# A change to a kernel

A Trainium2 kernel in Tile. Each change is traced through the code before it is run; then its result is given, and at the end why.

## The inputs

From the reference program:

~~~python
D_MODEL = 1024
BATCH = 1
SEQ = 512
DEPTH = 1
DEC_BATCH = 8
DEC_SEQ = 8
PAST_LEN = 256
PAGE_SIZE = 128
H_A = 8
HD_A = 64
W_A = H_A * HD_A
DECAY_LORA = 64
AAA_LORA = 64
GATE_LORA = 128
RWKV_SPLITS = [W_A, 2 * W_A, 3 * W_A, 3 * W_A + DECAY_LORA, 3 * W_A + DECAY_LORA + AAA_LORA]
RWKV_COLS = 3 * W_A + DECAY_LORA + AAA_LORA + GATE_LORA
H_B = 4
HD_B = 64
W_B = H_B * 2 * HD_B
DIFF_COLS = 3 * W_B
GATE_COLS = 2 * D_MODEL
N_COLS = RWKV_COLS + DIFF_COLS + GATE_COLS
D_FF = 4 * D_MODEL
Q_BLOCK = 128
NORM_EPS = 1e-6
GN_EPS = 64e-5
SUBLN_EPS = 1e-5
NEG = -1e30
kernel_name = "rwkv7_diffattn_gated_hybrid_step"
~~~

The reference program's inputs, by name, type and shape:

~~~text
x_prompt: float32 [1, 512, 1024]
x_sample: float32 [8, 8, 1024]
cache_k: float32 [1, 20, 128, 4, 128]
cache_v: float32 [1, 20, 128, 4, 128]
state_rwkv: float32 [1, 8, 8, 64, 64]
state_shift: float32 [1, 8, 1024]
page_table: int32 [8, 2]
w_in: float32 [1, 1024, 5376]
mu_shift: float32 [1, 1792]
w0: float32 [1, 512]
w2: float32 [1, 64, 512]
a0: float32 [1, 512]
a2: float32 [1, 64, 512]
g2: float32 [1, 128, 512]
k_k: float32 [1, 512]
k_a: float32 [1, 512]
r_k: float32 [1, 8, 64]
ln_x_w: float32 [1, 512]
ln_x_b: float32 [1, 512]
lam_q1: float32 [1, 64]
lam_k1: float32 [1, 64]
lam_q2: float32 [1, 64]
lam_k2: float32 [1, 64]
subln_g: float32 [1, 128]
w_br_a: float32 [1, 512, 1024]
w_br_b: float32 [1, 512, 1024]
w_out: float32 [1, 1024, 1024]
g_mix: float32 [1, 1024]
g_ffn: float32 [1, 1024]
w_up: float32 [1, 1024, 4096]
w_down: float32 [1, 4096, 1024]
g_final: float32 [1024]
~~~

## The kernel

This version passes the check below. Parts that the changes do not touch are left out, as marked.

~~~python
import math
from contextlib import ExitStack, contextmanager, nullcontext
import concourse.bass as bass
import concourse.tile as tile
from concourse import mybir
from concourse._compat import with_exitstack
F32 = mybir.dt.float32
F32R = mybir.dt.float32r
I32 = mybir.dt.int32
AF = mybir.ActivationFunctionType
ALU = mybir.AluOpType
AX = mybir.AxisListType
P = 128
D = 1024
KT = D // P
NPR = 512
NB = 8
NS = 64
NT = NPR + NS
NX = NT + NB
HA = 8
HB = 4
DFF = 4096
NCH = 9
KAPPA = 0.5 * math.exp(-0.5)
HALF = ((0, 288), (288, 288))
HALFX = ((0, 288), (288, 296))
V_MU, V_W0, V_A0, V_KK, V_KA, V_RK, V_LW, V_LB, V_GM, V_GF, V_GO, V_SUB, V_END = (
    0, 14, 18, 22, 26, 30, 34, 38, 42, 50, 58, 66, 67)
C_ID, C_OB, C_M, C_MS, C_LM, C_I32, C_HS, C_SEL, C_MB, C_CM, C_END = (
    0, 128, 256, 384, 512, 672, 704, 706, 738, 746, 748)
@with_exitstack
def tile_hybrid_step(ctx, tc, xT, xsT, ktab, vtab, s0T, ptab, w_in, vecs, w2a2, g2, lamv,
# ... lines 34 to 36 left out
    PE, VE, AE, GE = nc.tensor, nc.vector, nc.scalar, nc.gpsimd
    PS = bass.MemoryType.PSUM
    def pool(name, bufs=1, stack=ctx, **kw):
        return stack.enter_context(tc.tile_pool(name=name, bufs=bufs, **kw))
    def f32(ap):
        return ap.bitcast(F32)
    ring = {"job": 0}
    def act(out, in_, func=AF.Copy, **kw):
        ring["act"] = AE.activation(out=out, in_=in_, func=func, **kw)
    def tt(out, a, b, op, eng=None):
        ins = (eng or VE).tensor_tensor(out=out, in0=a, in1=b, op=op)
        if eng is None:
            ring["tt"] = ins
    def stt(out, a, s, b, op0, op1):
        VE.scalar_tensor_tensor(out=out, in0=a, scalar=s, in1=b, op0=op0, op1=op1)
    def ts(out, a, s1, op0, s2=None, op1=ALU.bypass, eng=None):
        (eng or VE).tensor_scalar(out=out, in0=a, scalar1=s1, scalar2=s2, op0=op0, op1=op1)
    def mm(out, lhsT, rhs, start=True, stop=True):
        ring["mm"] = PE.matmul(out=out, lhsT=lhsT, rhs=rhs, start=start, stop=stop)
        return ring["mm"]
    def tr(out, in_, idn):
        ring["mm"] = PE.transpose(out=out, in_=in_, identity=idn)
    def bc(ap, shape):
        return ap.broadcast_to(shape)
    FEED, LATE, FILL = -1000000, 500000, 1000000
    @contextmanager
    def prio(at):
        was, tc.cur_priority = tc.cur_priority, at
        yield
        tc.cur_priority = was
    MUL, ADD, SUB, MAX = ALU.mult, ALU.add, ALU.subtract, ALU.max
# ... lines 68 to 72 left out
    stat = pool("stat", 2)
    def bank(name):
        return psw.tile([P, 512], F32, tag="w", name=name)
    def tbank(name):
        return psc.tile([P, 512], F32, tag="t", name=name)
    def cbank(i, name):
        return (psy if i else psc).tile([P, 512], F32, tag=f"c{i}", name=name)
    vec = const.tile([P, V_END], F32, name="vec")
    nc.scalar.dma_start(out=vec, in_=vecs)
    c = const.tile([P, C_END], F32, name="cst_sb")
    nc.scalar.dma_start(out=c, in_=cst)
    ident = c[:, C_ID:C_ID + P]
    onesblk = c[:, C_OB:C_OB + P]
    ones1 = const.tile([P, 1], F32, name="ones1")
    VE.memset(ones1, 1.0)
    onesD = const.tile([P, 1], F32, name="onesD")
    VE.memset(onesD, 1.0 / D)
    warm = const.tile([P, 1], F32, name="warm")
    with prio(FEED - 1):
        act(warm, ones1)
    mhalf = const.tile([P, 20], F32, name="mhalf")
    GE.memset(mhalf, -0.5)
    onesP = const.tile([P, P], F32, name="onesP")
# ... lines 96 to 98 left out
        for _ in range(9):
            mm(up[:, :P], onesP, onesP)
    def v(i, n=1):
        return vec[:, i:i + n]
    def open_ring(stack, piece, bufs):
        ring.update(pool=pool(f"ring{piece}", bufs, stack=stack, reuse_waits="tile"), piece=piece)
    def load(src, kt, name):
        job = ring["job"] = ring["job"] + 1
        n = min(kt, ring["piece"])
        raws = []
        with prio(FEED + 1000 * job):
            for k0 in range(0, kt, n):
                raw = ring["pool"].tile([P, n, P], F32, tag="raw", name=f"raw_{name}_{k0}", bufs=3)
                ring["dma"] = nc.sync.dma_start(out=raw, in_=src[:, k0:k0 + n])
                raws.append(raw)
        return job, raws
    def stream(src, kt, xh, xl, spans, evac, name, raws=None, together=False, banks=None,
# ... lines 116 to 124 left out
        def halve(i):
            raw = raws[i]
            with prio(FEED + 1000 * job + 100 if banks is None else FEED + 1001 + 40 * i + job):
                if keep:
                    hi, lo = (t[:, i * n:(i + 1) * n] for t in keep)
                elif banks is None or i == 0:
                    hi = ring["pool"].tile([P, n, P], F32R, tag="hi", name=f"hi_{name}_{i}")
                    lo = ring["pool"].tile([P, n, P], F32R, tag="lo", name=f"lo_{name}_{i}")
                else:
                    hi, lo = (zp.tile([P, NT], F32R, tag=f"Pt{job - 1}", name=f"{half}_{name}_{i}", bufs=2)[
# ... lines 135 to 141 left out
        pss = banks or [psd.tile([P, 512], F32, tag="d", name=f"ps_{name}_{i}") for i in range(len(spans))]
        order = [(k, i) for i in range(len(spans)) for k in range(kt)]
        for k, i in sorted(order) if together else order:
# ... lines 145 to 153 left out
            if k == kt - 1:
                with prio(FEED + 1000 * job + 200 + 20 * i):
                    evac(ps[:, :w], t0, w)
    def finish(gen, at=None):
        n = 0
        if at is None:
            at = next(gen, None)
        while at is not None:
            with prio(FILL + at + n):
                at = next(gen, None)
            n += 1
    def dense(*args, **kw):
        finish(stream(*args, **kw))
    waiting = []
    def take(n):
        while waiting and n:
            if next(waiting[0], None) is None:
                waiting.pop(0)
            else:
                n -= 1
    def fill(n):
        with tc.issue_after(ring["mm"].ins):
            take(n)
    def settle(n):
        while len(waiting) > n:
            finish(waiting.pop(0))
    def colsum(out, src, sel, n):
        for t in range(5):
            m = min(P, NT - t * P)
            mm(out[:m, t * n:(t + 1) * n], src[:, t * P:t * P + m], sel)
    def rpow(dst, src, scale, eps):
        ts(dst, src, scale, MUL, eps, ADD)
        GE.tensor_tensor(out=dst, in0=dst, in1=mhalf[:dst.shape[0], :dst.shape[1]], op=ALU.pow)
    def spread(dst, r, name):
        for t in range(5):
            m = min(P, NT - t * P)
            pb = bank(f"pb_{name}_{t}")
            tr(pb[:, :m], bc(r[:m, t:t + 1], [m, P]), ident[:m, :m])
            act(dst[:, t * P:t * P + m], pb[:, :m])
# ... lines 193 to 197 left out
    xh = xp.tile([P, KT, NX], F32R, name="xh")
    xl = xp.tile([P, KT, NX], F32R, name="xl")
    rc = pool("rc", stack=ph1)
    R1 = rc.tile([P, NX], F32, name="R1")
    oa_d = tc.dram_tile([HB, P, NT], F32, name="oa_d")
# ... lines 203 to 207 left out
    with tc.tile_pool(name="xin", bufs=2, reuse_waits="tile") as xin:
        xt = [xin.tile([P, NT], F32, name=f"x{k}", bufs=1) for k in range(KT)]
        xs_ = xin.tile([P, KT, NB], F32, name="xs", bufs=1)
        acc = xin.tile([P, NT], F32, name="acc", bufs=1)
        with prio(FEED):
            nc.sync.dma_start(out=xt[0], in_=xT[:, 0])
        first = [(j + 1, []) for j in range(3)]
        for k in range(0, KT, 4):
            for j in range(3):
                with prio(FEED + 1000 + 10 * k + j):
                    name = f"raw_{'qkv'[j]}0_{k}"
                    if k == 0:
                        raw = ring["pool"].tile([P, 4, P], F32, tag="raw", name=name, bufs=3)
                    else:
                        raw = zw.tile([P, 1 + NX], F32, tag="z" if j else "tz", name=name,
                                      bufs=2 if j else 1)[:, :4 * P].rearrange("p (k w) -> p k w", k=4)
                    ring["dma"] = nc.sync.dma_start(out=raw, in_=w_in[14 + 4 * j][:, k:k + 4])
                    first[j][1].append(raw)
            with prio(FEED + 1005 + 10 * k):
                for i in range(max(k, 1), k + 4):
# ... lines 228 to 231 left out
        for k in range(KT):
            with prio(FEED + 1000 + 10 * k):
                act(xh[:, k, :NT], xt[k], scale=v(V_GM + k))
                stt(xl[:, k, :NT], xt[k], v(V_GM + k), f32(xh[:, k, :NT]), MUL, SUB)
        for k in range(KT):
            if k == 0:
                act(acc, xt[k], AF.Square)
            else:
                sq = xin.tile([P, NT], F32, name="sq")
                act(sq, xt[k], AF.Square)
                tt(acc, acc, sq, ADD)
        act(xh[:, :, NT:], xs_)
        tt(xl[:, :, NT:], xs_, f32(xh[:, :, NT:]), SUB)
        pst = tbank("pst1")
        with prio(FILL + 1155):
            colsum(pst, acc, ones1, 1)
    Pt = [None] * 14
    mu1 = rc.tile([P, 14], F32, name="mu1")
    ts(mu1, v(V_MU, 14), -1.0, MUL, 1.0, ADD, GE)
    hw0 = rc.tile([P, 8], F32, name="hw0")
    ts(hw0, v(V_W0, 8), 0.5, MUL, 0.0, ADD, GE)
    ka2 = rc.tile([P, 8], F32, name="ka2")
    ts(ka2[:, 0:4], v(V_KA, 4), 0.5, MUL, 0.0, ADD, GE)
    ts(ka2[:, 4:8], v(V_KA, 4), -0.5, MUL, 1.0, ADD, GE)
    wl = rc.tile([P, 512], F32, name="wl")
    al = rc.tile([P, 512], F32, name="al")
    GE.memset(wl[64:128], 0.0)
    GE.memset(al[0:64], 0.0)
    wg = rc.tile([P, 512], F32, name="wg")
    reset = rc.tile([P, NT], F32, name="reset")
    GE.memset(reset, 1.0)
    GE.memset(reset[:, 0:NPR:64], 0.0)
    GE.memset(reset[:, NPR::8], 0.0)
    attn = ExitStack()
    ap = pool("ap", stack=attn, reuse_waits="tile")
    qT = ap.tile([P, HB, NT], F32, name="qT")
    kT = ap.tile([P, HB, NT], F32, name="kT")
    vtok = ap.tile([P, 5, HB, P], F32, name="vtok")
    def ev_mul(dst):
        def f(ps, t0, n):
            tt(dst[:, t0:t0 + n], ps, R1[:, t0:t0 + n], MUL)
        return f
    def ev_late(dst):
        def f(ps, t0, n):
            act(dst[:, t0:t0 + n], ps)
        return f
    def heads(h, src, dst, name, banks=None):
        return stream(src, KT, xh, xl, HALF, (ev_mul if banks is None else ev_late)(dst), f"{name}{h}",
                      raws=first["qkv".index(name)] if banks else None, together=bool(banks), banks=banks)
    def qkv(h):
        vT = ap.tile([P, NT], F32, tag="vT", name=f"vT{h}", bufs=2)
# ... lines 283 to 286 left out
        else:
            two = lambda f: [f(0), f(1)]
            banks = (two(lambda i: psd.tile([P, 512], F32, tag="d", name=f"ps_q0_{i}")),
                     two(lambda i: bank(f"ps_k0_{i}")),
                     two(lambda i: cbank(i, f"ps_v0_{i}")))
            gens = [heads(h, *a, banks=b) for a, b in zip(three, banks)]
            at = 0
            for k in range(KT):
                for g in gens:
                    for _ in range(7 if k == 0 else 6):
                        with prio(FILL + 1000 + at):
                            next(g, None)
                        at += 1
            for g in gens:
                with prio(FILL + 1000 + at):
                    for _ in g:
                        pass
                at += 1
            r1 = stat.tile([P, 5], F32, tag="r", name="r1")
            sums = stat.tile([P, 5], F32, tag="s", name="s1")
            VE.memset(sums, 1.0)
            VE.tensor_copy(out=sums[:, 0:4], in_=pst[:, 0:4])
            VE.tensor_copy(out=sums[:64, 4:5], in_=pst[:64, 4:5])
            rpow(r1, sums, 1.0 / D, 1e-6)
            VE.memset(R1[:, NT:], 1.0)
            with prio(FILL + 4030):
                spread(R1, r1, "R1")
# ... lines 314 to 326 left out
    shs = ap.tile([P, KT, 9], F32, name="shs")
    for k in range(KT):
        x9 = stat.tile([P, 9], F32, tag="x9", name=f"x9_{k}")
# ... lines 330 to 334 left out
    bp = ap.tile([P, HB, 512], F32, name="bp")
    bs = ap.tile([P, 768], F32, name="bs")
    lv = ap.tile([64, 4], F32, name="lv")
    pti = ap.tile([1, 16], I32, name="pti")
# ... lines 339 to 346 left out
    def shifted(i):
        z = zw.tile([P, 1 + NX], F32, tag="z", name=f"Z{i}")
        GE.memset(z[:, 0:1], 0.0)
        def f(ps, t0, n):
            tt(z[:, 1 + t0:1 + t0 + n], ps, R1[:, t0:t0 + n], MUL)
        yield from stream(w_in[i], KT, xh, xl, HALFX, f, f"z{i}")
        tz = zw.tile([P, 1 + NX], F32, tag="tz", name=f"tz{i}", bufs=1)
        act(tz, z, scale=v(V_MU + i))
        p = zp.tile([P, NT], F32, tag=f"P{i}" if i >= 12 else f"Pt{i // 4}", name=f"P{i}", bufs=1 if i >= 12 else 2)
# ... lines 356 to 361 left out
    def zs(hp):
        return [shifted(i) for i in (hp, 4 + hp, 8 + hp)]
    def gate(g):
        gg = gs.tile([P, NT], F32, tag="gg", name=f"gg{g}")
        def ev(ps, t0, n):
            tt(gg[:, t0:t0 + n], ps, R1[:, t0:t0 + n], MUL)
            act(gg[:, t0:t0 + n], gg[:, t0:t0 + n], AF.Tanh, scale=0.5)
        yield from stream(w_in[26 + g], KT, xh, xl, HALF, ev, f"g{g}")
        nc.sync.dma_start(out=gt_d[g], in_=gg)
    def ob_halves():
        hi, lo = [], []
        for h in range(HB):
            o_ = rt.tile([P, NT], F32, tag="T", name=f"ob{h}", bufs=6)
            nc.sync.dma_start(out=o_, in_=ob_d[h])
            for half, lst in enumerate((hi, lo)):
                i = 2 * h + half
                if i < 6:
                    t = zp.tile([P, NT], F32R, tag=f"Pt{i // 2}", name=f"obh{i}", bufs=2)
                else:
                    t = zw.tile([P, 1 + NX], F32R, tag="z", name=f"obh{i}")
# ... lines 382 to 386 left out
    def branch_b(d):
        if not ob:
            ob.extend(ob_halves())
        gg = rt.tile([P, NT], F32, tag="T", name=f"gb{d}", bufs=6)
        nc.sync.dma_start(out=gg, in_=gt_d[KT + d])
        def ev(ps, t0, n):
            stt(gg[:, t0:t0 + n], gg[:, t0:t0 + n], 1.0, ps, ADD, MUL)
        yield from stream(w_brb[d], HB, ob[0], ob[1], HALF, ev, f"brb_{d}")
        nc.sync.dma_start(out=gt_d[KT + d], in_=gg)
    lpr = ap.tile([64, 2], F32, name="lpr")
# ... lines 397 to 399 left out
    le = ap.tile([P, 2], F32, name="le")
    act(le, pl[:, 0:2], AF.Exp)
    nlam = ap.tile([P, 1], F32, name="nlam")
    tt(nlam, le[:, 1:2], le[:, 0:1], SUB)
    ts(nlam, nlam, 0.2, SUB)
    cw = ap.tile([P, 1], F32, name="cw")
    stt(cw, c[:, C_CM + 1:C_CM + 2], nlam, c[:, C_CM:C_CM + 1], MUL, ADD)
    subg = ap.tile([P, 1], F32, name="subg")
    ts(subg, v(V_SUB), 0.8, MUL)
    flight = []
    def feed(unit=None):
        if unit is not None:
            flight.insert(0, unit)
        done, first = [], True
        for u in flight[:1] + flight[2:3] + flight[1:2] + flight[3:]:
            if first and not waiting:
                more = next(u, None)
            else:
# ... lines 418 to 424 left out
    kl = ap.tile([P, 2, NPR], F32R, name="kl")
    for cc in range(2):
        GE.memset(kl[64 - 64 * cc:128 - 64 * cc, cc].bitcast(F32), 0.0)
    def stacks(h):
        qs = ap.tile([P, 2, NPR], F32R, tag="qs", name=f"qs{h}", bufs=1)
        ks = ap.tile([P, 2, NPR], F32R, tag="ks", name=f"ks{h}", bufs=1)
        for cc in range(2):
            own, oth = slice(64 * cc, 64 * cc + 64), slice(64 - 64 * cc, 128 - 64 * cc)
            q, k = qT[own, h, :NPR], kT[own, h, :NPR]
            act(qs[own, cc], q)
            tt(qs[oth, cc], q, f32(qs[own, cc]), SUB)
            act(ks[own, cc], k)
            act(ks[oth, cc], k)
            tt(kl[own, cc], k, f32(ks[own, cc]), SUB)
        return qs, ks
    def prompt(h, qb, ot, ss, qs, ks):
        L = P * (qb + 1)
        sc = ap.tile([P, 2, 512], F32, tag="sc", name=f"sc{h}{qb}", bufs=3)
# ... lines 443 to 448 left out
        nmx = stat.tile([P, 2], F32, tag="nmx", name=f"nmx{h}{qb}", bufs=4)
        VE.tensor_reduce(out=nmx, in_=sc[:, :, :L], axis=AX.X, op=MAX, negate=True)
        z = stat.tile([P, 2], F32, tag="z", name=f"z{h}{qb}", bufs=4)
# ... lines 452 to 454 left out
        rz = stat.tile([P, 2], F32, tag="rz", name=f"rz{h}{qb}", bufs=4)
        VE.reciprocal(out=rz, in_=z)
# ... lines 457 to 462 left out
        attnT = ap.tile([P, 512], F32, tag="attnT", name=f"attnT{h}{qb}", bufs=3)
# ... lines 464 to 470 left out
        junk = ap.tile([P, P], F32, tag="junk", name=f"junk{h}{qb}", bufs=1)
# ... lines 472 to 474 left out
        rr = stat.tile([P, 4], F32, tag="rr", name=f"rr{h}")
# ... lines 476 to 483 left out
        obh = ap.tile([P, 512], F32, tag="obh", name=f"obh{h}", bufs=2)
        act(obh, pt, scale=subg)
        nc.gpsimd.dma_start(out=ob_d[h, :, :NPR], in_=obh)
    qbd = ap.tile([P, NB, HB, 32], F32, name="qbd")
    GE.memset(qbd, 0.0)
    osT = ap.tile([P, NB, HB, 8], F32, name="osT")
    scs = [ap.tile([P, 384], F32, name=f"scs{i}") for i in range(2)]
# ... lines 491 to 494 left out
    def pages(b, keys):
        lst = []
        with tc.issue_after(behind.ins):
# ... lines 498 to 500 left out
            for j in range(2):
                tg = "vp" if not keys else "vT" if j else "kp"
                t = ap.tile([P, NT if tg == "vT" else HB * P], F32, tag=tg, name=f"{'vk'[keys]}p{b}{j}",
# ... lines 504 to 509 left out
    def sample(b):
# ... lines 511 to 526 left out
        nmx = stat.tile([P, 1], F32, tag="nms", name=f"nms{b}")
        VE.tensor_reduce(out=nmx, in_=sc[:, :320], axis=AX.X, op=MAX, negate=True)
        z = stat.tile([P, 1], F32, tag="zs", name=f"zs{b}")
        act(sc[:, :320], sc[:, :320], AF.Exp, bias=nmx, accum_out=z)
        rz = stat.tile([P, 1], F32, tag="rzs", name=f"rzs{b}")
        VE.reciprocal(out=rz, in_=z)
# ... lines 533 to 537 left out
        pT = ap.tile([P, 3, P], F32, tag="pT", name=f"pT{b}", bufs=2)
# ... lines 539 to 545 left out
        orw = ap.tile([P, P], F32, tag="orw", name=f"orw{b}", bufs=2)
# ... lines 547 to 551 left out
    for h in range(HB):
# ... lines 553 to 558 left out
        ot = ap.tile([P, 4, P], F32, tag="ot", name=f"ot{h}", bufs=2)
        ss = stat.tile([P, 4], F32, tag="ss", name=f"ss{h}")
# ... lines 561 to 573 left out
    sg = Pt[13]
    act(sg, sg, AF.Tanh, scale=0.5)
    ts(sg, sg, 0.5, MUL, 0.5, ADD)
    waiting += zs(1)
    osf = osT.rearrange("p b h q -> p (b h q)")
    sqs = ap.tile([P, 3, P], F32, tag="pT", name="sqs", bufs=2)[:, :2].rearrange("p a t -> p (a t)")
    obs = ap.tile([P, HB, NS], F32, name="obs")
    act(sqs, osf, AF.Square)
    pss = bank("psq")
    for t in range(2):
        mm(pss[:, t:t + 1], sqs[:, t * P:(t + 1) * P], ones1)
# ... lines 585 to 587 left out
    rs = stat.tile([P, 2], F32, tag="rss", name="rss")
    VE.tensor_copy(out=rs, in_=pss[:, 0:2])
    rpow(rs, rs, 1.0 / P, 1e-5)
    for t in range(2):
        pb = bank(f"pbs{t}")
        tr(pb[:, :P], bc(rs[:, t:t + 1], [P, P]), ident)
        for h in range(HB):
            stt(obs[:, h, 32 * t:32 * t + 32].rearrange("p (b q) -> p b q", b=4),
                osT[:, 4 * t:4 * t + 4, h], subg,
                pb[:, :P].rearrange("p (b h q) -> p b h q", b=4, h=HB)[:, :, h], MUL, MUL)
    nc.gpsimd.dma_start(out=ob_d.rearrange("h p t -> p h t")[:, :, NPR:], in_=obs)
    attn.close()
    rk = ExitStack()
    rb_ = pool("rb_", 2, stack=rk, reuse_waits="tile")
    rt = pool("rt", 2, stack=rk, reuse_waits="tile")
    def ch(a):
        return a.rearrange("p (c t) -> p c t", t=64)
    def m3(ap_, n):
        q, w = ap_.shape
        return ap_.rearrange("p (o w) -> p o w", o=1).broadcast_to([q, n, w])
    toks = (0, P, 2 * P, 3 * P, NT - P)
    def two_chunks(name, src):
        for o, cs in ((0, ((0, 0, 8), (1, 1, 8))), (7 * 64, ((1, 8, 9),))):
            ps = bank(f"{name}_{o}")
            for i in range(1 if o else 4):
                tr(ps[:, i * P:(i + 1) * P], src[:, o + i * P:o + (i + 1) * P], ident)
            yield cs, ps
    pair = {}
    halves = [(par, slice(64 * par, 64 * par + 64)) for par in range(2)]
    def rwkv(hp):
        e = hp % 2
        own = pair.setdefault(hp // 2, {})
        hs = slice(hp * P, (hp + 1) * P)
        r, k, vv = Pt[hp], Pt[4 + hp], Pt[8 + hp]
        def tmp(tag, bufs=1):
            return rt.tile([P, NT], F32, tag="T", name=f"{tag}_{hp}", bufs=6)
        sq = tmp("sq")
        act(sq, k, AF.Square, scale=v(V_KK + hp))
        pn = bank(f"pn{hp}")
        for t, o in enumerate(toks):
            mm(pn[:, 2 * t:2 * t + 2], sq[:, o:o + P], c[:, C_HS:C_HS + 2])
        (fill if hp != 2 else take)(8)
        nr = stat.tile([P, 10], F32, tag="nr", name=f"nr{hp}")
        ts(nr, pn[:, 0:10], 1e-24, MAX)
        GE.tensor_tensor(out=nr, in0=nr, in1=mhalf[:, :10], op=ALU.pow)
        nb = rt.tile([P, 5, P], F32, tag="G", name=f"nb{hp}", bufs=3)
        own["nb"] = GE.tensor_copy(out=nb.rearrange("p t (a d) -> p (t a) d", a=2),
                       in_=nr.rearrange("p (a o) -> p a o", o=1).broadcast_to([P, 10, 64]))
        u = tmp("u")
        aa = tmp("aa")
        for t0, n in HALF:
            pw = bank(f"pw{hp}{t0}")
            mm(pw[:, :n], wl[:, hs], Pt[12][:, t0:t0 + n])
            act(u[:, t0:t0 + n], pw[:, :n], AF.Tanh, scale=0.5, bias=hw0[:, hp:hp + 1])
            pa = bank(f"pa{hp}{t0}")
            mm(pa[:, :n], al[:, hs], Pt[12][:, t0:t0 + n])
            act(aa[:, t0:t0 + n], pa[:, :n], AF.Tanh, scale=0.5, bias=hw0[:, 4 + hp:5 + hp])
        (fill if hp != 2 else take)(8)
        ts(u, u, 1.0, ADD)
        cum = tmp("cum")
        VE.tensor_tensor_scan(out=cum, data0=reset, data1=u, initial=0.0, op0=MUL, op1=ADD)
        pe = tmp("pe")
        act(pe, cum, AF.Exp, scale=-KAPPA)
        pc = rb_.tile([P, 16], F32, tag="pc", name=f"pc{hp}", bufs=4)
        VE.tensor_copy(out=pc[:, 0:8], in_=pe[:, 63:NPR:64])
        VE.tensor_copy(out=pc[:, 8:16], in_=pe[:, NPR + 7::8])
        pinv = tmp("pinv")
        act(pinv, cum, AF.Exp, scale=KAPPA)
        tt(cum, cum, u, SUB)
        pm = u
        act(pm, cum, AF.Exp, scale=-KAPPA)
        kk = sq
        pk, pks = bank(f"pk{hp}"), bank(f"pks{hp}")
        for t in range(4):
            tr(pk[:, t * P:(t + 1) * P], nb[:, t], ident)
        tr(pks[:, :P], nb[:, 4], ident)
        stt(kk[:, :NPR], k[:, :NPR], v(V_KK + hp), pk, MUL, MUL)
        pk = pks
        stt(kk[:, NPR:], k[:, NPR:], v(V_KK + hp), pk[:, 64:P], MUL, MUL)
        k2 = tmp("k2")
        act(k2, aa, AF.Identity, scale=ka2[:, hp:hp + 1], bias=ka2[:, 4 + hp:5 + hp])
        tt(k2, k2, k, MUL)
        rkp = tmp("rkp")
        stt(rkp, r, v(V_RK + hp), k2, MUL, MUL)
        bv = rb_.tile([P, NT], F32, tag="bv", name=f"bv{hp}", bufs=4)
        for t0, n in HALF:
            pbn = bank(f"pbn{hp}{t0}")
            mm(pbn[:, :n], onesblk, rkp[:, t0:t0 + n])
            tt(bv[:, t0:t0 + n], pbn[:, :n], vv[:, t0:t0 + n], MUL)
        KB = rt.tile([P, NCH, 2, 64], F32, tag="KB", name=f"KB{hp}", bufs=1)
        stt(aa, aa, 1.0, kk, ADD, MUL)
        ST = []
        for par, rows in halves:
            stt(KB[rows, :, par], ch(aa)[rows], 0.5, ch(pinv)[rows], MUL, MUL)
            tt(KB[rows, :, 1 - par], ch(k2)[rows], ch(pinv)[rows], MUL)
            st = rb_.tile([P, NCH, 2, 64], F32, tag=f"ST{par}", name=f"ST{par}_{hp}")
            stt(st[rows, :, 0], ch(kk)[rows], -1.0, ch(pm)[rows], MUL, MUL)
            tt(st[rows, :, 1], ch(r)[rows], ch(pe)[rows], MUL)
            ST.append(st)
        KBc = [KB[:, ci].rearrange("p a t -> p (a t)") for ci in range(NCH)]
        ABR = rb_.tile([P, NCH, 2, 64], F32, tag="ABR", name=f"ABR{hp}")
        for c0, cn, mk in ((0, 4, C_M), (4, 4, C_M), (8, 1, C_MS)):
            pAs = [bank(f"pA{hp}{d}{c0}") for d in range(2)]
            for i in range(cn):
                for d, pA in enumerate(pAs):
                    for par, rows in halves:
                        mm(pA[halves[par ^ d][1], i * P:(i + 1) * P], KB[rows, c0 + i, par ^ d], ST[par][rows, c0 + i])
            v3, f2 = ((lambda a: a[:, :cn * P].rearrange("p (c w) -> p c w", c=cn)),
                      (lambda a: a[:, c0:c0 + cn].rearrange("p c a t -> p c (a t)")))
            tt(f2(ABR), v3(pAs[0]), m3(c[:, mk:mk + P], cn), MUL)
            for par in range(2):
                oth = halves[1 - par][1]
                tt(f2(ST[par])[oth], v3(pAs[1])[oth], m3(c[oth, mk:mk + P], cn), MUL)
        yield
        if e == 0:
            own["SVU"] = rb_.tile([P, NCH, 2, 2, 64], F32, tag="SVU", name=f"SVU{hp}", bufs=1)
        SVU = own["SVU"][:, :, e]
        for cs, pV in two_chunks(f"pV{hp}", vv):
            for a, c0, c1 in cs:
                src = pV[64 * a:64 * a + 64].rearrange("p (c w) -> p c w", w=P)[:, :(c1 - c0 + 1) // 2]
                act(SVU[64:128, c0:c1:2, 0], src[:, :, 0:64])
                act(SVU[0:64, c0:c1:2, 1], src[:, :, 64:128])
        if hp >= 2:
            fill(8)
        KBt = rb_.tile([P, NCH, 2, 64], F32, tag="KBt", name=f"KBt{hp}")
        for c0, cn in ((0, 4), (4, 4), (8, 1)):
            pK = bank(f"pK{hp}{c0}")
            for i in range(cn):
                tr(pK[:, i * P:(i + 1) * P], KBc[c0 + i], ident)
            act(KBt[:, c0:c0 + cn].rearrange("p c a t -> p (c a t)"), pK[:, :cn * P])
        s0 = rt.tile([P, NB, 64], F32, tag="s0", name=f"s0_{hp}")
        nc.sync.dma_start(out=s0, in_=s0T[hp])
        (fill if hp == 3 else take)(8)
        pI = bank(f"pI{hp}")
        for b in range(NB):
            for par, rows in halves:
                mm(pI[rows, b * 16:b * 16 + 16].rearrange("p (a t) -> p a t", a=2),
                   s0[rows, b], ST[par][rows, 8, :, 8 * b:8 * b + 8])
        for par in range(2):
            rows = slice(64 * par, 64 * par + 64)
            for a in range(2):
                act(ST[par][rows, 8, a].rearrange("p (b t) -> p b t", b=NB),
                    pI[rows, 0:P].rearrange("p (b a t) -> p b a t", b=NB, a=2)[:, :, a])
            with tc.issue_after(own["nb"].ins) if hp < 2 else nullcontext():
                GE.tensor_copy(out=SVU[rows, 8, par], in_=c[rows, C_ID + 64 * par:C_ID + 64 * par + 64])
                GE.memset(SVU[rows, 0, par], 0.0)
        yield
        DT = rt.tile([P, NCH, 32], F32, tag="DT", name=f"DT{hp}")
        for g in range(4):
            gs = slice(32 * g, 32 * g + 32)
            act(DT[gs], ABR[gs, :, 0, 32 * (g % 2):32 * (g % 2) + 32])
        Y = rt.tile([P, NCH, 32], F32, tag="Y", name=f"Y{hp}", bufs=2)
        X = rt.tile([P, NCH, 32], F32, tag="X", name=f"X{hp}", bufs=2)
        tt(Y, DT, m3(c[:, C_LM:C_LM + 32], NCH), MUL)
        tt(Y, Y, m3(c[:, C_I32:C_I32 + 32], NCH), ADD)
        VE.transpose(out=X, in_=Y)
        def blocks(ps, lhs, rhs, n):
            for ci in range(n):
                for g in range(4):
                    gs = slice(32 * g, 32 * g + 32)
                    last = mm(ps[gs, ci * 32:ci * 32 + 32], lhs[gs, ci], rhs[gs, ci])
            with tc.issue_after(last.ins):
                take(9)
            return ps[:, :n * 32].rearrange("p (c s) -> p c s", c=n)
        with tc.issue_after(ring["mm"].ins):
            take(1)
        for l in range(1, 5):
            n = NCH if l < 3 else 8
            DM = rt.tile([P, NCH, 32], F32, tag="DM", name=f"DM{hp}_{l}")
            tt(DM[:, :n], DT[:, :n], m3(c[:, C_LM + 32 * l:C_LM + 32 * l + 32], n), MUL)
            W = rt.tile([P, NCH, 32], F32, tag="W", name=f"W{hp}_{l}")
            act(W[:, :n], blocks(tbank(f"pW{hp}{l}"), DM, X, n))
            tt(X[:, :n], X[:, :n], blocks(tbank(f"pZ{hp}{l}"), Y, W, n), ADD)
            VE.transpose(out=Y[:, :n], in_=X[:, :n])
        TT = rb_.tile([P, NCH, 64], F32, tag="TT", name=f"TT{hp}")
        pW = tbank(f"pWc{hp}")
        W = rt.tile([P, NCH, 32], F32, tag="W", name=f"Wc{hp}")
        quads = [(slice(64 * par, 64 * par + 32), slice(64 * par + 32, 64 * par + 64)) for par in range(2)]
        for ci in range(8):
            for b0, b1 in quads:
                mm(pW[b1, ci * 32:ci * 32 + 32], ABR[b0, ci, 0, 32:64], X[b0, ci])
        for b0, b1 in quads:
            act(W[b1, :8], pW[b1, :256].rearrange("p (c s) -> p c s", c=8))
        pC = tbank(f"pC{hp}")
        for ci in range(8):
            for b0, b1 in quads:
                mm(pC[b0, ci * 32:ci * 32 + 32], W[b1, ci], Y[b1, ci])
        for b0, b1 in quads:
            act(TT[b0, :8, 32:64], pC[b0, :256].rearrange("p (c s) -> p c s", c=8))
            act(TT[b0, :, 0:32], Y[b0])
            act(TT[b1, :, 32:64], Y[b1])
            with tc.issue_after(own["nb"].ins) if hp < 2 else nullcontext():
                GE.memset(TT[b0, 8:, 32:64], 0.0)
                GE.memset(TT[b1, :, 0:32], 0.0)
        own[e] = ST, KBt, TT, ABR, pc
        yield
        pF = bank(f"pF{hp}")
        vms = []
        for par in range(2):
            vm = rt.tile([P, NB, 64], F32, tag="G", bufs=3, name=f"vm{hp}{par}")
            tt(vm, m3(SVU[:, 8, par], NB),
               c[:, C_MB:C_MB + NB].rearrange("p (b o) -> p b o", o=1).broadcast_to([P, NB, 64]), MUL, GE)
            vms.append(vm)
        for par, rows in halves:
            mm(pF[rows], KBt[:, 8, par], vms[par].rearrange("p b i -> p (b i)"))
        sn = s0
        tt(sn, s0, pF.rearrange("p (b i) -> p b i", b=NB), ADD)
        tt(sn, sn, pc[:, 8:16].rearrange("p (b o) -> p b o", o=1).broadcast_to([P, NB, 64]), MUL)
        nc.gpsimd.dma_start(out=Ss[hp], in_=sn)
        yield
        y = own["y"][:, e]
        mean = stat.tile([P, NCH], F32, tag="mean", name=f"mean{hp}")
        VE.tensor_reduce(out=mean, in_=y, axis=AX.X, op=ADD)
        ts(mean, mean, 1.0 / 64, MUL)
        b9 = lambda a: a.rearrange("p (c o) -> p c o", o=1).broadcast_to([P, NCH, 64])
        tt(y, y, b9(mean), SUB)
        y2 = (rt.tile([P, NCH, 64], F32, tag="G", bufs=3, name=f"y2{hp}") if hp < 2 else
              rt.tile([P, NT], F32, tag="T", bufs=6, name=f"y2{hp}").rearrange("p (c d) -> p c d", c=NCH))
        act(y2, y, AF.Square)
        var = stat.tile([P, NCH], F32, tag="var", name=f"var{hp}")
        VE.tensor_reduce(out=var, in_=y2, axis=AX.X, op=ADD)
        rpow(var, var, 1.0 / 64, 64e-5)
        yield
        tt(y, y, b9(var), MUL)
        oa = rt.tile([P, NT], F32, tag="G", bufs=3, name=f"oa{hp}")
        if hp >= 2:
            half_rows(hp)
        for cs, pT_ in two_chunks(f"pTy{hp}", y.rearrange("p c t -> p (c t)")):
            for a, c0, c1 in cs:
                src = pT_[64 * a:64 * a + 64].rearrange("p (c w) -> p c w", w=P)[:, :(c1 - c0 + 1) // 2]
                for par, rows in halves:
                    act(ch(oa)[rows, c0:c1:2], src[:, :, 64 * par:64 * par + 64])
        ts(oa, oa, v(V_LW + hp), MUL, v(V_LB + hp), ADD)
# ... lines 821 to 823 left out
        for t0, n in HALF:
# ... lines 825 to 832 left out
    def half_rows(hp):
        oab[hp] = rb_.tile([P, 2, NT], F32R, tag=f"ST{hp % 2}", name=f"oab{hp}")
    def split(dst, src, t0, n):
        act(dst[:, 0, t0:t0 + n], src[:, t0:t0 + n])
        tt(dst[:, 1, t0:t0 + n], src[:, t0:t0 + n], f32(dst[:, 0, t0:t0 + n]), SUB)
    def chain(pr):
        own = pair[pr]
        SVU = own["SVU"]
        y = own["y"] = rt.tile([P, 2, NCH, 64], F32, tag="y", name=f"y{pr}", bufs=1)
        S = None
        def part(ps, j):
            return ps[:, P * j:P * j + P].rearrange("p (e i) -> p e i", e=2)
        def each(ps, f, first=False):
            lead = None
            for e in (1, 0):
                for par, rows in reversed(halves):
                    lhs, rhs = f(e, par, rows)
                    with tc.issue_after(lead.ins) if lead else nullcontext():
                        ring["mm"] = PE.matmul(out=ps[rows, e], lhsT=lhs, rhs=rhs, start=first and e == 1,
                                               stop=True, skip_group_check=True)
                    lead = lead or ring["mm"]
        def entry(ps, ci):
            for a in (1, 0):
                each(part(ps, a), lambda e, par, rows: (own[e][0][par][:, ci, a], SVU[:, ci, e, par]), a == 1)
            R = rt.tile([P, 2, 64], F32, tag="R", name=f"R{pr}{ci}", bufs=3)
            VE.tensor_copy(out=R, in_=part(ps, 0))
            return R
        def solve(ps, ci, R):
            each(part(ps, 2), lambda e, par, rows: (own[e][2][rows, ci], R[rows, e]))
        def solved(ps, ci):
            VE.tensor_copy(out=SVU[0:64, ci, :, 0], in_=part(ps, 2)[0:64])
            act(SVU[64:128, ci, :, 1], part(ps, 2)[64:128])
        def leave(ps, ci):
            each(part(ps, 1), lambda e, par, rows: (own[e][3][rows, ci, 1], SVU[rows, ci, e, par]))
            act(y[:, :, ci], part(ps, 1))
        owed = []
        for ci in range(8):
            here = [(cbank(ci % 2, f"pch{pr}{ci}"), ci)]
            R = entry(*here[0])
            if ci == 1:
                with tc.issue_after(ring["mm"].ins):
                    here.append((bank(f"pch{pr}8"), 8))
                    R8 = entry(*here[1])
            solve(*here[0], R)
            if ci == 1:
                with tc.issue_after(ring["mm"].ins):
                    solve(*here[1], R8)
            with tc.issue_after(ring["mm"].ins):
                for x in owed:
                    leave(*x)
# ... lines 883 to 885 left out
            pS = part(here[0][0], 3)
            each(pS, lambda e, par, rows: (own[e][1][:, ci, par], SVU[:, ci, e, par]))
            S2 = rt.tile([P, 2, 64], F32, tag="S", name=f"S{pr}{ci}", bufs=3)
            if S is None:
                VE.tensor_copy(out=S2, in_=pS)
            else:
                for e in range(2):
                    stt(S2[:, e], S[:, e], own[e][4][:, ci - 1:ci], pS[:, e], MUL, ADD)
            for e in range(2):
                pc = own[e][4][:, ci:ci + 1]
                if ci < 7:
                    ts(SVU[0:64, ci + 1, e, 0], S2[0:64, e], pc[0:64], MUL)
                    act(SVU[64:128, ci + 1, e, 1], S2[64:128, e], scale=pc[64:128])
                else:
                    So = rt.tile([P, 64], F32, tag="So", name=f"So{pr}{e}")
                    ts(So, S2[:, e], pc, MUL)
                    nc.gpsimd.dma_start(out=Sp[2 * pr + e], in_=So)
            S = S2
        with tc.issue_after(ring["mm"].ins):
            for x in owed:
                leave(*x)
    gens = [rwkv(hp) for hp in range(4)]
    def run(*stages):
        for hp in stages:
            while Pt[8 + hp] is None:
                take(2)
            next(gens[hp], None)
    waiting += zs(2) + zs(3) + [gate(g) for g in range(KT, 2 * KT)]
    ga = [gate(g) for g in range(KT)]
    waiting += ga[:5]
    run(0, 0)
    take(221)
    run(0, 1, 1)
    take(106)
    run(1)
    chain(0)
    run(0, 1, 2)
    take(190)
    run(2, 3)
    take(85)
    run(2, 0, 1, 3)
    take(38)
    run(3)
    waiting += [x for d in range(KT) for x in [branch_b(d)] + ga[5:][d:d + 1]]
    run(0, 1)
    chain(1)
    take(226)
    run(2, 3, 2, 3)
    for hp in range(2, 4):
        with tc.issue_after(ring["mm"].ins):
            take(30 if hp == 2 else 20)
            run(hp)
    for hp in range(2):
        o_ = rt.tile([P, NT], F32, tag="T", name=f"oa{hp}", bufs=6)
        nc.sync.dma_start(out=o_, in_=oa_d[hp])
        half_rows(hp)
        split(oab[hp], o_, 0, NT)
    take(2001)
    xs.close()
    mp = pool("mp", stack=fin, side="right", reuse_waits="tile")
    mh = mp.tile([P, KT, NT], F32R, name="mh")
    ml = mp.tile([P, KT, NT], F32R, name="ml")
    for d in range(KT):
        g = []
        for i in range(2):
            gg = rt.tile([P, NT], F32, tag="T", name=f"g{i}_{d}", bufs=6)
            nc.sync.dma_start(out=gg, in_=gt_d[KT * i + d])
            g.append(gg)
        def ev(ps, t0, n, d=d, g=g):
            a, b = (x[:, t0:t0 + n] for x in g)
            stt(a, a, 1.0, ps, ADD, MUL)
            tt(a, a, b, ADD)
            act(mh[:, d, t0:t0 + n], a, scale=0.5)
            stt(ml[:, d, t0:t0 + n], a, 0.5, f32(mh[:, d, t0:t0 + n]), MUL, SUB)
        dense(w_bra[d], HB, [o[:, 0] for o in oab], [o[:, 1] for o in oab], HALF, ev, f"bra_{d}")
    rk.close()
    ph1.close()
    fp = pool("fp", stack=ctx, reuse_waits="tile")
    BLK = ("b11", "b21", "b22", "t1", "t2", "t3", "t4")
    hb = {n: fp.tile([P, 2, 4, 288], F32R, tag=f"h_{n}", name=f"h_{n}", bufs=1) for n in BLK}
    ya = fp.tile([P, KT, NT], F32, name="ya")
    R2 = fp.tile([P, NT], F32, name="R2")
    M2 = fp.tile([P, NT], F32, name="M2")
    acc = fp.tile([P, NT], F32, name="acc2")
    sp_ = pool("sp", 4, stack=ctx, reuse_waits="tile")
    wt_ = pool("wt", 2, stack=fin, side="right", reuse_waits="tile")
    def put(n, k, src):
        act(hb[n][:, 0, k], src)
        tt(hb[n][:, 1, k], src, f32(hb[n][:, 0, k]), SUB)
    hfs = {}
    for i, d in enumerate((0, 4, 1, 5, 2, 6, 3, 7)):
        xr = wt_.tile([P, NT], F32, tag="xr", name=f"xr{d}")
        with prio(FEED + 1000 * (ring["job"] + 1) - 1):
            nc.sync.dma_start(out=xr, in_=xT[:, d])
        hf = hfs[d] = wt_.tile([P, NT], F32, tag="hf", name=f"hf{d}", bufs=3)
        k = d % 4
        def ev(ps, t0, n, d=d, k=k, xr=xr, hf=hf):
# ... lines 983 to 985 left out
            if d < 4:
                if t0 == 0:
                    put("b11", k, h)
                else:
                    t1 = wt_.tile([P, 288], F32, tag="t", name=f"t1_{k}", bufs=4)
# ... lines 991 to 993 left out
            elif t0:
                for n, x, y in (("t2", h, hfs["t1", k]), ("t3", h, hfs[k][:, 288:])):
                    t = hfs[n] = wt_.tile([P, 288], F32, tag="t", name=f"{n}_{k}", bufs=4)
# ... lines 997 to 999 left out
            else:
                put("b21", k, h)
                t4 = wt_.tile([P, 288], F32, tag="t", name=f"t4_{k}", bufs=4)
# ... lines 1003 to 1005 left out
        for j, (t0, n) in enumerate(HALF):
# ... lines 1007 to 1014 left out
    LAST = ((0, 320), (320, 256))
# ... lines 1016 to 1020 left out
    def up_pair(f1):
        f2 = f1 + 1
        for f in (f1, f2):
            qs[f] = hq_pool.tile([P, 2, NT], F32R, tag="q", name=f"q{f}")
        with prio(FEED + 1000 * (ring["job"] + 1)):
            rows = [sp_.tile([P, 2, 4, P], F32, tag="raw", name=f"a{f}", bufs=3) for f in (f1, f2)]
# ... lines 1027 to 1029 left out
        s12, s34 = (sp_.tile([P, 2, 4, P], F32, tag="s", name=f"s{i}_{f1}", bufs=2) for i in (12, 34))
        def halve(x, two, after):
            pl = sp_ if two else ring["pool"]
            shape = [P, 2, 4, P] if two else [P, 4, P]
            hi, lo = (pl.tile(shape, F32R, tag=t + "2" * two, name=f"{t}{after}_{f1}", bufs=3)
                      for t in ("hi", "lo"))
            with prio(FEED + 1000 * (ring["job"] + after) + 100):
                act(hi, x)
                tt(lo, x, f32(hi), SUB)
            return [(hi[:, i], lo[:, i]) for i in range(2)] if two else (hi, lo)
# ... lines 1040 to 1049 left out
        def e(n):
            return ft.tile([P, LAST[0][1]], F32, tag=n[0], name=f"{n}_{f1}", bufs=4 if n[0] == "c" else 1)[:, :288]
        def product(lhs, blk, ps, start, stop):
            job = ring["job"] = ring["job"] + 1
            i = 0
            skip = not (start and stop)
            for k in range(4):
                for l, h in ((lhs[0], 0), (lhs[0], 1), (lhs[1], 0)):
                    with prio(FILL + 1000 * job + i):
                        ring["mm"] = PE.matmul(out=ps[:, :288], lhsT=l[:, k], rhs=hb[blk][:, h, k],
                                               start=start and i == 0, stop=i == 11,
                                               skip_group_check=skip)
                    i += 1
            return prio(FEED + 1000 * job + 200)
        def out(f, half, c, r=None):
            sp = slice(288 * half, 288 * half + 288)
            r = c if r is None else r
            act(r, c, AF.Relu)
            act(r, r, AF.Square)
            act(qs[f][:, 0, sp], r)
            tt(qs[f][:, 1, sp], r, f32(qs[f][:, 0, sp]), SUB)
# ... lines 1071 to 1096 left out
    def down(c, ds):
        q, half = divmod(c, 2)
        his, los = ([qs[4 * c + k][:, i] for k in range(4)] for i in range(2))
        for d in ds:
            if c == 0:
                with prio(FEED + 1000 * ring["job"] + 150):
                    tt(ya[:, d], ya[:, d], M2, MUL)
            def ev(ps, t0, n, d=d):
                o = ya[:, d, t0:t0 + n]
                tt(o, o, ps, ADD)
            dense(w_down[q, d][:, 4 * half:4 * half + 4], 4, his, los, HALF, ev, f"dn{c}{d}")
    for ch in range(8):
# ... lines 1109 to 1123 left out
    rows = []
    for d, n in enumerate((None, "t1", "b11", "t2", "b21", "t3", "b22", "t4")):
        if n:
            t = fp.tile([P, 2, 4, 288], F32R, tag=f"h_{n}", name=f"w3_{d}", bufs=1)
            t = t.rearrange("p i k t -> p (i k t)")
            rows.append([t[:, D * i:D * i + D].rearrange("p (k w) -> p k w", k=KT) for i in range(2)])
        else:
            rows.append([sp_.tile([P, 2, 4, P], F32R, tag=h, name=f"{h}w3", bufs=3).rearrange("p i k w -> p (i k) w")
                         for h in ("hi2", "lo2")])
    qh, ql = ([qs[24 + k][:, i] for k in range(KT)] for i in range(2))
    two = []
    for t0, n in LAST:
        span, last = slice(t0, t0 + n), []
        for d in range(KT):
            def ev(ps, t0, n, d=d):
                o = ya[:, d, span]
                r = ft.tile([P, LAST[0][1]], F32, tag="c", name=f"fin{d}{t0}", bufs=4)
# ... lines 1141 to 1145 left out
                else:
                    sq = ft.tile([P, LAST[0][1]], F32, tag="c", name=f"sqf{d}{t0}", bufs=4)
# ... lines 1148 to 1172 left out
        tiles = [(t, min(P, n - t)) for t in range(0, n, P)]
        sums = stat.tile([P, 5], F32, tag="s", name=f"s3{t0}")
# ... lines 1175 to 1188 left out
        r3 = stat.tile([P, 5], F32, tag="r", name=f"r3{t0}")
        w = slice(0, len(tiles))
        GE.tensor_tensor(out=r3[:, w], in0=sums[:, w], in1=mhalf[:, w], op=ALU.pow)
# ... lines 1192 to 1195 left out
        R3 = ft.tile([P, LAST[0][1]], F32, tag="R3", name=f"R3{t0}")
# ... lines 1197 to 1221 left out
        same = (s32 >> (l + 1)) == (t32 >> (l + 1))
# ... lines 1223 to 1226 left out
    row = np.arange(P)
    rh, rc, rq = row // 32, (row % 32) // 8, row % 8
# ... lines 1229 to 1280 left out
_OUTS = [('yT', (P, KT, NT)), ('kTo', (P, HB, NT)), ('vTo', (HB, P, NT)), ('Sp', (4, P, 64)),
# ... lines 1282 to 1296 left out
def kernel(**inputs):
# ... lines 1298 to 1301 left out
    for name, a in _pack(inputs).items():
        arrays[f"in_{name}_dram"] = a
        args.append(nc.dram_tensor(f"in_{name}_dram", a.shape, mybir.dt.from_np(a.dtype),
                                   kind="ExternalInput").ap())
    for name, shape in _OUTS:
        args.append(nc.dram_tensor(f"out_{name}_dram", shape, F32, kind="ExternalOutput").ap())
# ... lines 1308 to 1312 left out
~~~

## The check

Each version is built for the chip and then run in the instruction-level simulator with its race detector on. The run must end, and the outputs must be finite and agree with the reference within bounds. A version can fail by a data race, a semaphore race, a deadlock, NaN or inf, wrong values, a read of memory that it has not written, or a refusal by the build. The simulator fills memory that was never written with NaN and refuses most reads of bytes that still belong to an earlier tile. Tile gives a tile its slot at its first write; tiles of one tag take their slots in the order in which the code first writes them, while other ready work may be reordered; a deadlock over slots is found when the kernel is built. The race detector takes semaphore waits and drains, with what follows from them, as order. Queue order serves between TensorE's matmuls and transposes, except in the row-tile case below; on another engine it does not order a compute instruction's write after an earlier compute instruction's read, whatever the distance. It also counts as data races, when nothing orders them, two engines on one PSUM bank and 32-partition quadrant, reads included; two matmuls from different row tiles of one tiling mode into one bank and quadrant; and two Pool instructions in which different Q7 cores both read or both write the same 16 partitions, the cores being counted from each operand's start partition. A wait on an engine's compute instruction covers its earlier compute instructions. Most reads of SBUF or PSUM bytes last written under another tensor's name are refused, padding included.

## Change 1, to the kernel above

~~~diff
--- before.py
+++ after.py
@@ -250,6 +250,8 @@
     ts(mu1, v(V_MU, 14), -1.0, MUL, 1.0, ADD, GE)
     hw0 = rc.tile([P, 8], F32, name="hw0")
     ts(hw0, v(V_W0, 8), 0.5, MUL, 0.0, ADD, GE)
+    nkk = rc.tile([P, 4], F32, name="nkk")
+    ts(nkk, v(V_KK, 4), -1.0, MUL, 0.0, ADD, GE)
     ka2 = rc.tile([P, 8], F32, name="ka2")
     ts(ka2[:, 0:4], v(V_KA, 4), 0.5, MUL, 0.0, ADD, GE)
     ts(ka2[:, 4:8], v(V_KA, 4), -0.5, MUL, 1.0, ADD, GE)
@@ -629,7 +631,7 @@
         (fill if hp != 2 else take)(8)
         nr = stat.tile([P, 10], F32, tag="nr", name=f"nr{hp}")
         ts(nr, pn[:, 0:10], 1e-24, MAX)
-        GE.tensor_tensor(out=nr, in0=nr, in1=mhalf[:, :10], op=ALU.pow)
+        VE.reciprocal(out=nr, in_=nr)
         nb = rt.tile([P, 5, P], F32, tag="G", name=f"nb{hp}", bufs=3)
         own["nb"] = GE.tensor_copy(out=nb.rearrange("p t (a d) -> p (t a) d", a=2),
                        in_=nr.rearrange("p (a o) -> p a o", o=1).broadcast_to([P, 10, 64]))
@@ -649,8 +651,8 @@
         pe = tmp("pe")
         act(pe, cum, AF.Exp, scale=-KAPPA)
         pc = rb_.tile([P, 16], F32, tag="pc", name=f"pc{hp}", bufs=4)
-        VE.tensor_copy(out=pc[:, 0:8], in_=pe[:, 63:NPR:64])
-        VE.tensor_copy(out=pc[:, 8:16], in_=pe[:, NPR + 7::8])
+        act(pc[:, 0:8], cum[:, 63:NPR:64], AF.Exp, scale=-KAPPA)
+        act(pc[:, 8:16], cum[:, NPR + 7::8], AF.Exp, scale=-KAPPA)
         pinv = tmp("pinv")
         act(pinv, cum, AF.Exp, scale=KAPPA)
         tt(cum, cum, u, SUB)
@@ -671,33 +673,43 @@
         stt(rkp, r, v(V_RK + hp), k2, MUL, MUL)
         bv = rb_.tile([P, NT], F32, tag="bv", name=f"bv{hp}", bufs=4)
         for t0, n in HALF:
-            pbn = bank(f"pbn{hp}{t0}")
+            pbn = tbank(f"pbn{hp}{t0}")
             mm(pbn[:, :n], onesblk, rkp[:, t0:t0 + n])
             tt(bv[:, t0:t0 + n], pbn[:, :n], vv[:, t0:t0 + n], MUL)
         KB = rt.tile([P, NCH, 2, 64], F32, tag="KB", name=f"KB{hp}", bufs=1)
         stt(aa, aa, 1.0, kk, ADD, MUL)
-        ST = []
-        for par, rows in halves:
-            stt(KB[rows, :, par], ch(aa)[rows], 0.5, ch(pinv)[rows], MUL, MUL)
-            tt(KB[rows, :, 1 - par], ch(k2)[rows], ch(pinv)[rows], MUL)
-            st = rb_.tile([P, NCH, 2, 64], F32, tag=f"ST{par}", name=f"ST{par}_{hp}")
-            stt(st[rows, :, 0], ch(kk)[rows], -1.0, ch(pm)[rows], MUL, MUL)
-            tt(st[rows, :, 1], ch(r)[rows], ch(pe)[rows], MUL)
-            ST.append(st)
+        stt(KB[:, :, 0], ch(aa), 0.5, ch(pinv), MUL, MUL)
+        tt(KB[:, :, 1], ch(k2), ch(pinv), MUL)
+        ST = [rb_.tile([P, NCH, 2, 64], F32, tag=f"ST{par}", name=f"ST{par}_{hp}") for par in range(2)]
+        stt(ST[0][:, :, 0], ch(k), nkk[:, hp:hp + 1], ch(pm), MUL, MUL)
+        tt(ST[0][:, :, 1], ch(r), ch(pe), MUL)
+        act(ST[1][64:128], ST[0][64:128])
         KBc = [KB[:, ci].rearrange("p a t -> p (a t)") for ci in range(NCH)]
         ABR = rb_.tile([P, NCH, 2, 64], F32, tag="ABR", name=f"ABR{hp}")
-        for c0, cn, mk in ((0, 4, C_M), (4, 4, C_M), (8, 1, C_MS)):
-            pAs = [bank(f"pA{hp}{d}{c0}") for d in range(2)]
-            for i in range(cn):
-                for d, pA in enumerate(pAs):
-                    for par, rows in halves:
-                        mm(pA[halves[par ^ d][1], i * P:(i + 1) * P], KB[rows, c0 + i, par ^ d], ST[par][rows, c0 + i])
-            v3, f2 = ((lambda a: a[:, :cn * P].rearrange("p (c w) -> p c w", c=cn)),
-                      (lambda a: a[:, c0:c0 + cn].rearrange("p c a t -> p c (a t)")))
-            tt(f2(ABR), v3(pAs[0]), m3(c[:, mk:mk + P], cn), MUL)
-            for par in range(2):
-                oth = halves[1 - par][1]
-                tt(f2(ST[par])[oth], v3(pAs[1])[oth], m3(c[oth, mk:mk + P], cn), MUL)
+        def quarter(par, d, ps, at, ci):
+            return mm(ps[halves[par ^ d][1], at:at + P], KB[halves[par][1], ci, d], ST[par][halves[par][1], ci])
+        def clip(x, c0, cn):
+            return x[:, c0:c0 + cn].rearrange("p c a t -> p c (a t)")
+        for first, group in ((2, ((0, 4, C_M),)), (6, ((8, 1, C_MS), (4, 4, C_M)))):
+            todo, out = [], []
+            for c0, cn, mk in group:
+                if cn == 1:
+                    ps = bank(f"pA{hp}{c0}")
+                    ps = [ps[:, d * P:(d + 1) * P] for d in range(2)]
+                else:
+                    ps = [bank(f"pA{hp}{d}{c0}") for d in range(2)]
+                todo += [(par, d, ps[d], i * P, c0 + i) for i in range(cn) for d in range(2) for par in (1, 0)]
+                out.append((c0, cn, mk, [x[:, :cn * P].rearrange("p (c w) -> p c w", c=cn) for x in ps]))
+            lead = quarter(*todo.pop(first))
+            with tc.issue_after(lead.ins):
+                for x in todo:
+                    quarter(*x)
+            for c0, cn, mk, x in out:
+                tt(clip(ABR, c0, cn), x[0], m3(c[:, mk:mk + P], cn), MUL)
+            for c0, cn, mk, x in out:
+                for par in range(2):
+                    oth = halves[1 - par][1]
+                    tt(clip(ST[par], c0, cn)[oth], x[1][oth], m3(c[oth, mk:mk + P], cn), MUL)
         yield
         if e == 0:
             own["SVU"] = rb_.tile([P, NCH, 2, 2, 64], F32, tag="SVU", name=f"SVU{hp}", bufs=1)
@@ -714,7 +726,10 @@
             pK = bank(f"pK{hp}{c0}")
             for i in range(cn):
                 tr(pK[:, i * P:(i + 1) * P], KBc[c0 + i], ident)
-            act(KBt[:, c0:c0 + cn].rearrange("p c a t -> p (c a t)"), pK[:, :cn * P])
+            pKv = pK[:, :cn * P].rearrange("p (c a t) -> p c a t", c=cn, a=2)
+            act(KBt[:, c0:c0 + cn, 0], pKv[:, :, 0])
+            act(KBt[0:64, c0:c0 + cn, 1], pKv[64:128, :, 1])
+            act(KBt[64:128, c0:c0 + cn, 1], pKv[0:64, :, 1])
         s0 = rt.tile([P, NB, 64], F32, tag="s0", name=f"s0_{hp}")
         nc.sync.dma_start(out=s0, in_=s0T[hp])
         (fill if hp == 3 else take)(8)
@@ -914,7 +929,7 @@
     ga = [gate(g) for g in range(KT)]
     waiting += ga[:5]
     run(0, 0)
-    take(221)
+    take(110)
     run(0, 1, 1)
     take(106)
     run(1)
~~~

### Trace

1. Hunks in order.
- H1: new tile `nkk` [128,4] in pool `rc`, the negated `V_KK` columns, written on GpSimd.
- H2: `nr` becomes 1/x on VectorE instead of x^-0.5 on GpSimd.
- H3: `pc` is computed by ScalarE from `cum` instead of copied from `pe`.
- H4a: `pbn` moves from `bank` (psw, tag "w") to `tbank` (psc, tag "t").
- H4b: `KB[:, :, 0]` and `KB[:, :, 1]` are written on all 128 partitions without the parity swap; `ST[0]` is written whole, slot 0 from `k` and `nkk`; `ST[1][64:128]` is copied from it.
- H4c: the pA matmuls are regrouped with a lead; chunk 8 uses one bank for both d; output rows stay `par ^ d`.
- H5: `KBt` evacuation split in three, the token halves of slot 1 swapped.
- H6: `take(221)` becomes `take(110)`.

2. H1. `vec` is loaded by DMA before; immediates -1.0 and 0.0, SBUF in and out, so GpSimd touches no PSUM. Input and output both start at partition 0. `nkk` has one writer, ahead of its first read in `rwkv(0)`. 16 bytes per partition before padding. Closed.

3. H2 with H4b: does the algebra survive? Let n² = sum of (k·kkw)² per token and head, which is `pn`. Before: `kk` = k·kkw/n; `aa` becomes (aa+1)·kk; b = 0.5·aa·pinv; a = -kk·pm. The pair carries 1/n each. After: `kk` = k·kkw/n², so b carries 1/n²; `stt(ST[0][:, :, 0], ch(k), nkk..., ch(pm), MUL, MUL)` gives a = -k·kkw·pm with no norm. With token t: a' = a·n_t, b' = b/n_t. The solve U = (I - A_ab)^-1(...) becomes U'_t = n_t·U_t, and every consumer pairs U'_t with b'_t (state update through `KBt`, output through `ABR[..., 1]`), so n_t cancels. `kk` has no other printed reader after the change. `k` is not overwritten: `tt(k2, k2, k, MUL)` only reads it. The clamp `1e-24` bounds 1/x at 1e24, finite in fp32. The rescaling is exact in algebra.

4. H3. `pe` = exp(-KAPPA·cum), so the same values result provided `cum` is read before `tt(cum, cum, u, SUB)`. Both `act` lines stand above it in program order, and Tile tracks that write-after-read across engines. Columns 63,127,...,511 give 8; 519,527,...,575 give 8. Shapes match `pc[:, 0:8]` and `pc[:, 8:16]`.

5. H4a. Can tag "t" deadlock? `pst` is released after `sums` is copied in `qkv(0)`. Other printed "t" tiles (`pW`, `pZ`, `pWc`, `pC`) are written and read inside stage 3 with no `yield` between. Each `pbn` is read by the `tt` right below its matmul. The buffer counts of psc and psw are left out. No "t" tile lives across a stage, so one slot suffices.

6. H4b, who writes `ST[1]`? Rows 64:128 by the `act` copy, all 9 chunks. Rows 0:64 by `tt(clip(ST[par], c0, cn)[oth], ...)` for par=1, chunks 0-3, 8, 4-7: all nine. `ST[0][64:128]` is first head 1's data, read by the copy, then overwritten by the par=0 `tt`; program order gives Tile the dependency. Nothing unwritten is read.

7. H4c values. Old: `KB[rows, par]` = b, `KB[rows, 1-par]` = k; index `par ^ d` gave b for d=0 (par=0 slot 0, par=1 slot 1) and k for d=1. New: index d, slot 0 = b, slot 1 = k. Same operands, same output rows. The masks `mk` follow their chunks.

8. H5. Old transposed rows: par=0 columns had b tokens on 0:64, k tokens on 64:128; par=1 columns had k on 0:64, b on 64:128. New transpose has b on 0:64, k on 64:128 for both. The swap puts k into `KBt[0:64, .., 1]` and b into `KBt[64:128, .., 1]`, restoring the old layout. One PSUM input, one engine on `pK`; partition shifts by 64 on ScalarE are the form of the `SVU` copies, with dim 0 stepping one row. Values agree.

9. H4c banks. Row tile = start partition of `KB[rows]`: par=0 rows 0:64, par=1 rows 64:128. Output partitions: (par0,d0) 0:64, (par1,d0) 64:128, (par0,d1) 64:128, (par1,d1) 0:64. For cn=4, d=0 and d=1 have separate banks, and in each bank the two row tiles write different quadrants. Old code had this for chunk 8 too, through `pAs = [bank(...) for d in range(2)]`.

10. Chunk 8 now: `ps = bank(f"pA{hp}{c0}")`, `ps = [ps[:, d * P:(d + 1) * P] for d in range(2)]`. One bank, columns 0:128 and 128:256. Partitions 0:64 (quadrants 0,1) receive (par0,d0) from row tile 0 and (par1,d1) from row tile 64. Partitions 64:128 receive (par1,d0) from row tile 64 and (par0,d1) from row tile 0. All four have K=64, M=64: one tiling mode. The Trainium skill, "PSUM — Partial Sum Buffer", states that different row tiles cannot access one bank at the same time, that software must synchronise them, and that a different address in the same bank and quadrant still collides.

11. Does anything order these pairs? Second group `todo`: index 0 (1,0,c8), 1 (0,0,c8), 2 (1,1,c8), 3 (0,1,c8), 4 (1,0,c4), 5 (0,0,c4), 6 (1,1,c4). `pop(6)` leads with a chunk 4 matmul. `tc.issue_after(lead.ins)` adds only a no-sync edge on the same queue. Then entries 1 and 2 are adjacent: row tiles 0 and 64, both into quadrants 0,1 of the chunk 8 bank. Their columns are disjoint, so no byte overlaps; Tile gives two TensorE instructions queue order only, and the check does not count queue order across row tiles. A wait on an input (`KB` from VectorE, `ST[1]` from ScalarE) orders a matmul after that producer, not after another matmul; those producers precede the group, and the lead, par=1 d=1, already absorbs the waits on `KB[:, :, 1]` and the `ST[1]` copy. The evacuating `tt` lines come after all matmuls of the group. No line separates the pair, and it arises at hp=0.

12. Written-bits in that shared bank: every `mm` has start=True, stop=True and overwrites; a clear touches bits, not data, and nothing accumulates. No wrong value from this.

13. PSUM slots: the second group holds three "w" tiles at once (chunk 8, two for chunk 4), since the lead writes the d=1 bank and readers follow the whole group; before, two. The psw depth is left out. First-write order: lead bank, chunk 8 bank, d=0 bank, as coded. A depth of 2 would deadlock only if a reader needed a blocked write: `tt(clip(ABR...), x[0])` for chunk 8 needs only entries 0-3, but its release also needs the later ST `tt`, which the scheduler may reorder. Not settled by printed lines; the choice to pack chunk 8 into one bank suggests a budget of three.

14. H6. `waiting` holds `zs(1)` onward; fewer steps are drained before `run(0, 1, 1)`. `run` has `while Pt[8 + hp] is None: take(2)`, so `rwkv(1)` never starts without its inputs. Tags `Pt0..2` have bufs=2: `zs(2)` reuses hp=0's slots, and taking it later in program order only relaxes that. `take(2001)` drains the remainder. The yield counts of `stream` are left out.

15. Weighing. Values, layouts and first writes trace clean (steps 3-8). The chunk 8 bank takes two row tiles per quadrant with no wait between them, independent of schedule, at hp=0 (steps 10-11). A slot deadlock on "w" is possible only on an unseen depth, and a build refusal is not shown by any printed line. The forecast is a PSUM bank conflict reported as a data race.

Verdict before the run: it fails with a data race (chance of passing: 14 in 100).

### Result

The version failed with a data race.

~~~text
PsumBankConflict: PSUM bank conflict (core 0): PE WRITE(pA08_2843) and the earlier PE WRITE(pA08_2843) both use PSUM bank 3, partitions 0-31, and nothing orders them: the earlier instruction is PE instruction #1382 and engine PE is only synchronized with PE instructions through #1373. PSUM collision: two Tensor Engine matmuls from different row tiles (stationary operands at SBUF partitions 0 and 64, tiling mode 64x64) write the same PSUM bank quadrant (partitions 0-63 and 0-63) without ordering. The PE array runs different row tiles of one tiling mode concurrently; on trn2 this is NRT error 1004 (PSUM_COLLISION) at 4 or more fp32 columns per matmul and silently wrong sums at 1-2 columns.
Prior Instruction I-2848 :  PE Matmult out=[dt.float32@pA08_2843_set:[[512, 64], [1, 128]]] in=[dt.float32@ST0_0_2816_set+1024:[[1152, 64], [1, 128]], dt.float32@KB0_2812_set+1024:[[1152, 64], [1, 64]]] start_tensor_calc=True stop_tensor_calc=True tile_size=(64, 64) tile_position=(0, 0) 
Current Instruction I-2849 :  PE Matmult out=[dt.float32@pA08_2843_set+128:[[512, 64], [1, 128]]] in=[dt.float32@ST1_0_2817_set+74752:[[1152, 64], [1, 128]], dt.float32@KB0_2812_set+74816:[[1152, 64], [1, 64]]] start_tensor_calc=True stop_tensor_calc=True tile_size=(64, 64) tile_position=(64, 0) 
  Fi
~~~

## Trying a fix

Steps 10 and 11 found it: `pA08_2843` is chunk 8's shared bank at hp=0. Prior I-2848, PE #1382, comes from row tile 0; current I-2849, at +128, from row tile 64. PE is synchronized only through #1373. The message is cut at "Fi". Each d needs its own bank.

~~~diff
--- before.py
+++ after.py
@@ -695,6 +695,5 @@
             for c0, cn, mk in group:
                 if cn == 1:
-                    ps = bank(f"pA{hp}{c0}")
-                    ps = [ps[:, d * P:(d + 1) * P] for d in range(2)]
+                    ps = [bank(f"pA{hp}0{c0}"), tbank(f"pA{hp}1{c0}")]
                 else:
                     ps = [bank(f"pA{hp}{d}{c0}") for d in range(2)]
~~~

With d=0 and d=1 of chunk 8 in separate banks, each bank and quadrant receives one row tile, as the four-chunk groups already have. The second group still holds three "w" tiles, a count that got through the build; it adds one "t" tile, whose earlier users `pbn` are read before and independently. Remaining risk: a later fault hidden by this one, such as a Pool ordering shift from the moved `pow`, or a "t" slot at a left-out line. Chance of passing: 77 in 100.

The patched version passed the check.

The run confirms that separate banks for chunk 8 remove the collision and that the whole change then builds and agrees with the reference; it tested no other hunk alone, and the patched version was not run on a chip. The patch cures the fault without adding a wait between matmuls. It gives up packing chunk 8 into one "w" bank and takes a "t" tile in its place.

## Why change 1 failed

The rule is the one that step 10 takes from the Trainium skill, "PSUM — Partial Sum Buffer": different row tiles of one tiling mode must not write one bank and quadrant unsynchronised. The skill reports error 1004 at 4 or more fp32 columns. These matmuls write 128, so a chip would be harmed too.

Before the change, `pAs = [bank(f"pA{hp}{d}{c0}") for d in range(2)]` protected chunk 8: each d had its own bank, where the two row tiles wrote different quadrants. The separate tiles of the repair also part the unreported pair on partitions 64-127.

The trace in hindsight. Steps 10 and 11 decided it, with the pair, the bank and hp=0 as the run then reported them. Step 9 had already set out the safe layout that the repair returns to.

Steps 13 and 14 left open what the depth of `psw` and the yields of `stream` would decide; the "budget of three" in step 13 was a guess. Step 5 needed no depth beyond one "t" slot, but like the patch it took for granted that no left-out line holds a "t" tile in the way. The failing version was built and ran, which settles the slot-deadlock doubt of step 13 for it. The patched version also holds three "w" tiles in that group, with one "t" tile more, and passed.

No second fault showed. The patched version keeps the rescaling of step 3, the swap of step 8 and `take(110)`, and its outputs agree with the reference. That bears the three out together, on the inputs of the check.

To carry over. When matmuls share a PSUM bank, as when a change packs two outputs into column slices of one tile, list each matmul's operand start partition and output quadrants. Two row tiles of one tiling mode must not write the same bank and quadrant without a real wait or an explicit drain between them; separate tiles avoid this, disjoint columns and queue order do not.
